# A change to a kernel

A Trainium2 kernel in Tile. Each change is traced through the code before it is run; then its result is given, and at the end why.

## The inputs

From the reference program:

~~~python
D_MODEL = 1024
BATCH = 1
SEQ = 512
DEPTH = 2
CHUNK = 64
N_A_LAYERS = DEPTH // 2
N_B_LAYERS = DEPTH - N_A_LAYERS
A_HEADS = 8
A_KEY_DIM = 128
A_VAL_DIM = D_MODEL // A_HEADS
A_FORGET_DIM = A_HEADS * A_KEY_DIM
A_IN_DIM = 2 * A_FORGET_DIM + 2 * D_MODEL
B_HEADS = 16
B_HEAD_DIM = D_MODEL // B_HEADS
B_DIM = B_HEADS * B_HEAD_DIM
B_PAST_CHUNKS = 8
B_BAND = (B_PAST_CHUNKS + 1) * CHUNK
REL_CLIP = 256
N_REL = REL_CLIP + CHUNK
FFN_DIM = -(-8 * D_MODEL // (3 * 256)) * 256
NORM_EPS = 1e-6
N_MOD = 6
MASK_VALUE = -1e30
MIN_FORGET = 1e-30
DEPTH_2 = 1
D_INNER = D_MODEL
M_WIDTH = D_INNER // 2
M_HEADS = 4
M_HEAD_DIM = M_WIDTH // M_HEADS
H_WIDTH = D_INNER - M_WIDTH
H_GROUPS = 8
HYENA_ORDER = 2
N_DIR = 2
CHUNK_2 = 128
FILTER_EMB = 33
FILTER_HIDDEN = 64
N_SIN = 3
DECAY_TARGET = 1e-2
FAST_DECAY_PCT = 0.3
SLOW_DECAY_PCT = 1.5
D_FF = 4 * D_MODEL
N_GATE = 2 * N_DIR * M_HEADS
EPS = 1e-6
OFF_MQ = 0
OFF_MK = OFF_MQ + M_WIDTH
OFF_HV = OFF_MK + M_WIDTH
def setup_inputs(seed=0):
    out = dict(first_inputs(seed))
    for name, value in second_inputs(seed + 1).items():
        if name != "x":
            out[name + "_2"] = value
    return out
def setup_inputs(seed=0):
    import zlib
    import numpy as np
    out = dict(_drawn_inputs(seed))
    spreads = {}
    factors = {'norm_mix': 6.774,
     'norm_ffn': 4.657,
     'a_out_norm': 7.838,
     'kv_norm': 8.0,
     'b_rel_bias': 2.927}
    for name, (base, spread) in spreads.items():
        noise = np.random.default_rng([zlib.crc32(name.encode()), seed]).standard_normal(out[name].shape)
        drawn = base * np.exp(spread * noise) if base else spread * noise
        out[name] = __import__('jax').numpy.asarray(drawn.astype(out[name].dtype))
    for name, factor in factors.items():
        out[name] = (out[name] * factor).astype(out[name].dtype)
    return out
~~~

## The kernel

This version passes the check below. Parts that the changes do not touch are left out, as marked.

~~~python
from contextlib import ExitStack, contextmanager
import numpy as np
import concourse.bass as bass
import concourse.tile as tile
from concourse import mybir
F32 = mybir.dt.float32
F32R = mybir.dt.float32r
U8 = mybir.dt.uint8
AF = mybir.ActivationFunctionType
ALU = mybir.AluOpType
PSUM = bass.MemoryType.PSUM
T = 512
NC8 = 8
PLACES = 15
RAW = 4
LOW = 2
SQP = 0
FO, FO2, MP = -1, -1, 0
PATIENCE = 150.0
HORIZON = 0.0
HP, HO = 2, 0
PACE = 2500.0
ALL = slice(0, T)
HALF = (slice(0, 256), slice(256, 512))
TS8 = [slice(i * 128, i * 128 + 128) for i in range(8)]
TS = TS8[:4]
# ... lines 27 to 79 left out
def prep(inp):
# ... lines 81 to 83 left out
    mod = np.concatenate([a["mod_w"][0], a["kv_mod_w"], a["mod_w"][1]], axis=1)
# ... lines 85 to 114 left out
    qq, mm = np.arange(128)[:, None], np.arange(512)[None, :]
# ... lines 116 to 122 left out
    for blk, src in enumerate((0, 8, 4, 12)):
# ... lines 124 to 172 left out
        self.w, self.r, self.by = {}, {}, {}
        self.table = 0
        self.held = []
# ... lines 176 to 183 left out
        ps = dims[0][0] or 1
        lo = hi = ap.offset % ps
        for st, n in dims[1:]:
# ... lines 187 to 201 left out
        name, ps, lo, hi = g
# ... lines 203 to 249 left out
        for name, ps, lo, hi in op.ins + op.outs:
            w, by = self._arr(self.w, name, ps)[lo:hi], self._arr(self.by, name, ps)[lo:hi]
            s = max(s, (w - self.SAME[op.eng] * (by == code)).max())
        for name, ps, lo, hi in op.outs:
# ... lines 254 to 257 left out
        name, ps, lo, hi = self.region(ap)
# ... lines 259 to 261 left out
        for name, ps, lo, hi in op.ins:
            a = self._arr(self.r, name, ps)[lo:hi]
            np.maximum(a, end + op.hold, out=a)
        for name, ps, lo, hi in op.outs:
# ... lines 266 to 398 left out
    def tile(self, shape, dt, name=None, tag=None, bufs=1):
        if tag is None:
            return self.pool.tile(shape, dt, name=name)
        old = self.given.setdefault(tag, [])
        if len(old) >= bufs:
            self.plan.flush(old[-bufs])
        t = self.pool.tile(shape, dt, tag=tag, bufs=bufs, name=name)
        if len(old) >= bufs:
            self.plan.follow(old[-bufs], t)
        old.append(t.tensor.name)
        return t
# ... lines 410 to 426 left out
class Kern:
    def __init__(self, ctx, tc, I, out, stop=None):
        self.ctx, self.tc, self.I, self.out, self.stop = ctx, tc, I, out, stop
# ... lines 430 to 435 left out
        self.wp = pool("w")
        self.ps = pool("ps", space=PSUM)
# ... lines 438 to 441 left out
        self.uh = t([128, 8, T], F32R, name="uh")
        self.ul = t([128, 8, T], F32R, name="ul")
# ... lines 444 to 448 left out
        self.ident = t([128, 128], F32, name="ident")
# ... lines 450 to 460 left out
    def pool(self, name, **k):
        with self.tc.tile_pool(name=name, bufs=1, **k) as p:
# ... lines 463 to 469 left out
        for k in range(0, 8, 4):
            self.nc.sync.dma_start(out=self.h[:, k:k + 4, :], in_=xT[:, k:k + 4, :])
    def V(self, name, i=None):
        a, b = VEC[name]
        return self.vec[:, a:b] if i is None else self.vec[:, a + i:a + i + 1]
    def t512(self, tag="t", bufs=4, dt=F32, n=T):
        return self.tmp.tile([128, n], dt, tag=tag, bufs=bufs, name=tag)
    def banks(self, n):
        if len(self.banks_free) < n:
            yield lambda: len(self.banks_free) >= n
        last = {i: float(self.plan.last_use(x)) if x else 0.0 for i, x in self.banks_free.items()}
        take = sorted(last, key=last.get)[:n]
        for i in take:
            del self.banks_free[i]
        yield last[take[-1]]
        out = []
        for i in take:
            b = self.ps.tile([128, T], F32, tag=f"b{i}", bufs=1, name=f"b{i}")
            self.bank_of[b.tensor.name] = i
            out.append(b)
        return out
    def free(self, *bs):
        for b in bs:
            self.banks_free[self.bank_of.pop(b.tensor.name)] = b.tensor.name
    def st(self):
        return self.ps.tile([128, T], F32, tag="st", bufs=1, name="st")
    def spawn(self, gen, prio=1, oprio=0):
        j = Job(gen, prio, oprio)
        self.jobs.append(j)
        return j
# ... lines 500 to 536 left out
        if not all(j.done for j in jobs):
# ... lines 538 to 554 left out
    def place(self, dt):
        i = min(self.places, key=lambda i: self.plan.last_use(self.places[i]) if self.places[i] else 0.0)
        del self.places[i]
        return self.wp.tile([128, 1024], dt, tag=f"w{i}", bufs=1, name="w"), i
    def give(self, t, i):
        self.places[i] = t.tensor.name
    def load(self):
        while self.n_dma < len(self.ent) and len(self.places) > 2 + self.reserve and len(self.raws) < RAW:
            kind, src, key = self.ent[self.n_dma]
# ... lines 564 to 569 left out
        for n, (kind, src, key) in enumerate(self.ent):
# ... lines 571 to 594 left out
        for _ in range(n):
# ... lines 596 to 609 left out
    def split(self, src, hi, lo):
        nc = self.nc
        nc.scalar.activation(out=hi, in_=src, func=AF.Copy)
        nc.vector.tensor_tensor(out=lo, in0=src, in1=hi.bitcast(F32), op=ALU.subtract)
    def mod_block(self, key, raw):
        nc = self.nc
        s, kc, jp = key
# ... lines 617 to 648 left out
    def mod(self, i):
        return self.mods[:, i * 8:i * 8 + 8]
    def mm3(self, ps, wh, wl, xh, xl, first, last):
        mm = self.nc.tensor.matmul
        mm(ps, lhsT=wh, rhs=xh, start=first, stop=False)
        mm(ps, lhsT=wh, rhs=xl, start=False, stop=False)
        mm(ps, lhsT=wl, rhs=xh, start=False, stop=last)
    def unit_mm(self, ps, u, off, kcs, xh, xl, sl, flag=None):
        hi, lo = u
        for i, kc in enumerate(kcs):
# ... lines 659 to 665 left out
        ps, = yield from self.banks(1)
# ... lines 667 to 729 left out
    def sq_add(self, src, acc, first, scale=1.0, eng=None):
# ... lines 731 to 740 left out
    def col(self, n=4):
        return self.tmp.tile([128, 8], F32, tag="col", bufs=8, name="col")[:, :n]
    def col_sums(self, acc, sl, sel=None):
        ps = self.st()
        sel = self.ones[:, 0:1] if sel is None else sel
        tiles, g = range(sl.start // 128, sl.stop // 128), sel.shape[1]
        for j, i in enumerate(tiles):
            self.nc.tensor.matmul(ps[:, j * g:j * g + g], lhsT=acc[:, TS[i]], rhs=sel, start=True, stop=True)
        return ps[:, :len(tiles) * g]
    def col_rsqrt(self, x, out, scale=1.0 / 1024):
        self.nc.scalar.activation(out=out, in_=x, func=AF.Sqrt, scale=scale, bias=self.eps)
        self.nc.vector.reciprocal(out, out)
    def spread(self, ps, col, groups=1):
        for j in range(col.shape[1] // groups):
            n = 128 // groups
            for g in range(groups):
                c = col[:, j * groups + g:j * groups + g + 1].to_broadcast([128, n])
                self.nc.tensor.matmul(ps[g * n:g * n + n, TS[j]], lhsT=c, rhs=self.ident, start=True, stop=True)
    def token_rms(self, sq, scale, sel=None):
        g = 1 if sel is None else sel.shape[1]
        c = self.col(4 * g)
        self.col_rsqrt(self.col_sums(sq, ALL, sel), c, scale)
        yield [c]
        ps, = yield from self.banks(1)
        self.spread(ps, c, g)
        return ps
    def make_u(self, r, sl, s, b, uh, ul, pace=None):
        nc = self.nc
        n = sl.stop - sl.start
        prev = None
        for kc in range(9):
            if pace:
                yield "pace"
            t = None
            if kc < 8:
                t = self.t512()[:, :n]
                nc.vector.scalar_tensor_tensor(out=t, in0=self.h[:, kc, sl], scalar=s[:, kc:kc + 1],
                                               in1=r, op0=ALU.mult, op1=ALU.mult)
                nc.scalar.activation(out=uh[:, kc, sl], in_=t, func=AF.Identity, bias=b[:, kc:kc + 1])
            if prev is not None:
                nc.vector.scalar_tensor_tensor(out=ul[:, kc - 1, sl], in0=prev, scalar=b[:, kc - 1:kc],
                                               in1=uh[:, kc - 1, sl].bitcast(F32), op0=ALU.add, op1=ALU.subtract)
            prev = t
# ... lines 784 to 788 left out
        sl = HALF[half]
# ... lines 790 to 794 left out
        ps, = yield from self.banks(1)
# ... lines 796 to 815 left out
    def ffn(self, l, chains, g, after_norm, extra=None):
        nc = self.nc
        nxt = {}
# ... lines 819 to 824 left out
        for p, (c0, c1) in enumerate(FFN_PARTS):
            m0 = c0
            if p == 0:
                pss = yield from self.first_group([("fi", l, m) for m in (0, 22, 1, 23)], chains, self.uh, self.ul)
# ... lines 829 to 831 left out
            for m in range(m0, c1):
                pg = yield from self.full_unit(("fi", l, m), self.uh, self.ul)
                pu = yield from self.full_unit(("fi", l, m + 22), self.uh, self.ul)
                act(m - c0, pg, pu)
            keys = [("fo", l, p, mo) for mo in range(8)]
            if p < len(FFN_PARTS) - 1:
                yield from self.out_gemm(keys, range(c1 - c0), self.bh, self.bl, self.resid(g(), None))
                continue
            stats = self.t512("nacc", 1)
            def after(half):
# ... lines 842 to 847 stand in the diff
            mk8 = hp.tile([128, 8, 128], U8, name="mk8")
            for i in range(2):
                t = self.t512()
# ... lines 851 to 856 stand in the diff
                if h % 4 < 2:
                    return self.h[:, 4 * (h % 4) + "qfkg".index(n), :]
                return hp.tile([128, T], F32, tag=f"{n}{h % 4}", bufs=1, name=n)
            def ev_q(h, ps):
# ... lines 861 to 863 left out
                ev["q", h] = q
            def ev_z(h, ps):
# ... lines 866 to 868 left out
                nc.scalar.activation(out=k, in_=ps, func=AF.Sigmoid, scale=-1.0)
# ... lines 870 to 880 left out
            def do_v(pair):
                pss = yield from self.tok_pair("av", pair)
                if pair > 1:
                    yield from self.wait(*heads[:2 * pair - 2])
                if pair % 2:
                    vh = hp.tile([128, 4, 256], F32R, tag="vh", bufs=1, name="vh")
                    vl = hp.tile([128, 4, 256], F32R, tag="vl", bufs=1, name="vl")
                else:
                    vh, vl = (x[:, 6:8, :].rearrange("p a (b c) -> p (a b) c", b=2) for x in (self.bh, self.bl))
                for tt in range(4):
                    self.split(pss[tt][:, :256], vh[:, tt, :], vl[:, tt, :])
                self.free(*pss)
                ev["v", 2 * pair] = ev["v", 2 * pair + 1] = (vh, vl)
            pss = yield from self.first_group([("aq", 0), ("az", 0), ("ag", 0)], chains, self.uh, self.ul)
            ev_q(0, pss[0])
# ... lines 896 to 902 stand in the diff
                    if h > 3:
                        yield from self.wait(heads[h - 4])
# ... lines 905 to 911 stand in the diff
            yield from self.out_gemm([("aoA", m) for m in range(8)], range(5), self.bh, self.bl,
                                     self.resid(g1, None), flag="ao")
            yield from self.wait(*heads)
        return (yield from self.tail("aoB", g1, then_next))
    def tail(self, key, g1, then_next):
        stats = self.t512("nacc", 1)
        nxt = {}
        def after(half):
            nxt[half] = self.spawn(self.norm_half(stats, half, then_next), -1, -1)
        yield from self.proj_tail(key, (5, 6, 7), self.resid(g1, stats), after)
        return nxt
    def tok_pair(self, key, pair):
        mm = self.nc.tensor.matmul
        pss = None
        for half in range(2):
# ... lines 927 to 929 left out
            for i in range(4):
# ... lines 931 to 933 left out
                for tt in range(4):
                    ts, o = TS[tt], pss[tt][:, :256]
                    mm(o, lhsT=self.uh[:, kc, ts], rhs=hi[:, ws], start=kc == 0, stop=False)
                    mm(o, lhsT=self.uh[:, kc, ts], rhs=lo[:, ws], start=False, stop=False)
                    mm(o, lhsT=self.ul[:, kc, ts], rhs=hi[:, ws], start=False, stop=kc == 7)
            self.done(u)
        return pss
    def lower_bound(self, hp):
        nc = self.nc
        a = self.V("a_lb")
        sm = hp.tile([128, 8], F32, name="sm")
        lb = hp.tile([128, 8], F32, name="lb")
        oml = hp.tile([128, 8], F32, name="oml")
        nc.vector.tensor_tensor(out=sm, in0=a, in1=a, op=ALU.subtract)
        nc.scalar.activation(out=sm, in_=sm, func=AF.Exp)
        nc.vector.reciprocal(lb, sm)
        nc.vector.tensor_tensor(out=sm, in0=sm, in1=lb, op=ALU.mult)
# ... lines 951 to 957 stand in the diff
        vc = TS[h % 2]
        mm, tt = nc.tensor.matmul, nc.vector.tensor_tensor
        if h > 1:
            yield from self.wait(heads[h - 2])
        at = hp.tile([128, 4, 128], F32, tag="at", bufs=2, name="at")
        yield [q, k]
        ps, = yield from self.banks(1)
        for i in range(4):
            mm(ps[:, TS[i]], lhsT=k[:, TS[i]], rhs=q[:, TS[i]], start=True, stop=True)
        qf = q
        tt(out=qf, in0=q, in1=f, op=ALU.mult)
        tt(out=at, in0=ps.rearrange("p (i t) -> p i t", i=4), in1=self.ident.unsqueeze(1).to_broadcast([128, 4, 128]),
# ... lines 970 to 998 left out
        x = self.t512()[:, :384].rearrange("p (i t) -> p i t", i=3)
        tsc = nc.vector.tensor_scalar
        tsc(out=x[:, 0, :], in0=qf[:, TS[3]], scalar1=dt[:, 2:3], scalar2=None, op0=ALU.mult)
        tsc(out=x[:, 1, :], in0=qf[:, TS[2]], scalar1=dt[:, 1:2], scalar2=None, op0=ALU.mult)
        tsc(out=x[:, 2, :], in0=x[:, 0, :], scalar1=dt[:, 1:2], scalar2=None, op0=ALU.mult)
        yield [x]
        pa, pb = yield from self.banks(2)
        for ps, c, i, b in ((pa, 0, 0, qf[:, TS[1]]), (pa, 1, 0, x[:, 1, :]), (pa, 2, 0, x[:, 2, :]),
                            (pa, 3, 2, qf[:, TS[3]]), (pb, 0, 1, qf[:, TS[2]]), (pb, 1, 1, x[:, 0, :])):
            mm(ps[:, TS[c]], lhsT=k[:, TS[i]], rhs=b, start=True, stop=True)
        if not self.rows_free:
# ... lines 1010 to 1028 stand in the diff
        for i in range(4):
            c0 = min(i * 128, 256)
            self.mm3(po[:, c0:], vh[:, i, vc], vl[:, i, vc], rows[i][0], rows[i][1], i == 0, i == 3)
        self.rows_free = True
        sq = self.t512("hs", 2)
        nc.scalar.activation(out=sq, in_=po, func=AF.Square)
        yield [sq]
        pr = yield from self.token_rms(sq, 1.0 / 128)
        r = self.t512("hs", 2)
        nc.scalar.activation(out=r, in_=pr, func=AF.Copy)
        self.free(pr)
        tt(out=r, in0=po, in1=r, op=ALU.mult)
        self.free(po)
        nc.vector.scalar_tensor_tensor(out=r, in0=r, scalar=self.V("a_out_norm", 0), in1=g, op0=ALU.mult, op1=ALU.mult)
        if h > 5:
            yield from self.wait(heads[h - 1])
        self.split(r, self.bh[:, h, :], self.bl[:, h, :])
        self.flags.add(("ao", h))
    def tok_major(self, key, nhalf, xh, xl, evict):
        mm = self.nc.tensor.matmul
# ... lines 1049 to 1064 left out
    def attention(self, ukv, chains, mix1, g1, then_next):
# ... lines 1066 to 1070 left out
        def kev(p, ps):
            for e, t in enumerate((self.bh, self.bl)):
                a, c = slice(64 * e, 64 * e + 64), slice(64 - 64 * e, 128 - 64 * e)
                self.split(ps[a, :], t[a, p, :], t[c, p, :])
# ... lines 1075 to 1078 left out
        mj = self.spawn(mix1(), 0)
# ... lines 1080 to 1082 left out
        yield from self.tok_major("kv", 2, ukh, ukl, lambda c, tt, ps: nc.scalar.activation(
            out=v[:, tt, c * 512:c * 512 + 512], in_=ps, func=AF.Copy))
        yield from self.wait(mj)
# ... lines 1086 to 1091 stand in the diff
                    b = self.t512("hs", 2)
                    nc.gpsimd.dma_start(out=b, in_=self.I["rbias"][h])
                    bias[h] = b
            load_bias(0)
            load_bias(1)
            heads = []
            for p in range(8):
                ps = yield from self.full_unit(("bq", p), self.uh, self.ul)
                if p:
                    yield from self.flag("scored", 2 * p - 1)
                for e in range(2):
                    sl = slice(64 * e, 64 * e + 64)
                    for r in (sl, slice(64 - 64 * e, 128 - 64 * e)):
                        nc.scalar.activation(out=qz[e][0][r, :], in_=ps[sl, :], func=AF.Copy, scale=0.125)
                    nc.vector.scalar_tensor_tensor(out=qz[e][1][sl, :], in0=ps[sl, :], scalar=0.125,
                                                   in1=qz[e][0][sl, :].bitcast(F32), op0=ALU.mult, op1=ALU.subtract)
                self.free(ps)
# ... lines 1109 to 1122 stand in the diff
        if h >= 2:
            yield from self.flag("transposed", h - 2)
        k, rows_e = (self.bh, self.bl)[e][:, p, :], slice(64 * e, 64 * e + 64)
        b = bias.pop(h)
        pr = [ap.tile([128, (j + 1) * 128], F32, tag=f"p{j}", bufs=2, name="pr") for j in range(4)]
        st = ap.tile([128, 16], F32, tag="st", bufs=3, name="st")
        mx, sm = st[:, 0:4], st[:, 4:8]
        for j in (3, 2, 1, 0):
            w = (j + 1) * 128
            n = max(w, 256)
            yield [qz[0], qz[1], k, b]
            ps, = yield from self.banks(1)
            mm(ps[:, :n], lhsT=qz[0][:, TS[j]], rhs=k[:, :n], start=True, stop=False)
            mm(ps[:, :n], lhsT=qz[1][rows_e, TS[j]], rhs=k[rows_e, :n], start=False, stop=True)
            nc.vector.tensor_tensor_reduce(out=pr[j], in0=ps[:, :w], in1=b[:, 512 - w:], scale=1.0, scalar=-3e38,
# ... lines 1138 to 1140 left out
        load_bias(h + 2)
        nc.vector.tensor_scalar(out=st[:, 8:12], in0=mx, scalar1=-1.0, scalar2=None, op0=ALU.mult)
        for j in (3, 2, 1, 0):
# ... lines 1144 to 1172 stand in the diff
        po, = yield from self.banks(1)
        for i in range(4):
            c0 = min(i * 128, 256)
            w = vs[:, i, :, :].rearrange("p x d -> p (x d)")
            mm(po[:, c0:], lhsT=w, rhs=rows[i][0], start=i == 0, stop=False)
            mm(po[:, c0:], lhsT=w, rhs=rows[i][1], start=False, stop=i == 3)
        self.flags.add(("pv", h))
        o = pair["o"]
        a, c = slice(64 * e, 64 * e + 64), slice(64 - 64 * e, 128 - 64 * e)
        nc.scalar.activation(out=o[a, :], in_=po[c, :], func=AF.Copy)
        nc.vector.tensor_tensor(out=o[a, :], in0=po[a, :], in1=o[a, :], op=ALU.add)
        self.free(po)
        if e == 1:
            self.split(o, self.bh[:, p, :], self.bl[:, p, :])
            self.flags.add(("bo", p))
    def filters(self, fp):
        nc, I = self.nc, self.I
        mm = nc.tensor.matmul
        pos = fp.tile([33, T], F32, name="pos")
        fw = fp.tile([128, 256 + 2048], F32, name="fw")
        win = fp.tile([128, 4, T], F32, name="win")
        fb = fp.tile([1, 1024], F32, name="fb")
# ... lines 1195 to 1201 left out
        def gen():
            sml = self.small
            ts, stt = nc.vector.tensor_scalar, nc.vector.scalar_tensor_tensor
            abh, abl = (x[:, 4:8, :].rearrange("p (o x) t -> p o x t", o=2) for x in (self.uh, self.ul))
            cur = pos
            for i in range(3):
                kk, n = 33 if i == 0 else 64, 128 if i == 2 else 64
                nxt = fp.tile([n, T], F32, tag=f"a{i}", bufs=1, name="a")
                for sl in HALF:
                    yield [cur[:, sl], fw]
                    ps, = yield from self.banks(1)
                    mm(ps[:n, :256], lhsT=fw[:kk, i * 64:i * 64 + n], rhs=cur[:kk, sl], start=True, stop=True)
                    a, k = nxt[:, sl], self.t512()[:n, :256]
                    ts(out=a, in0=ps[:n, :256], scalar1=sml[:n, i:i + 1], scalar2=sml[:n, 3 + i:4 + i],
                       op0=ALU.add, op1=ALU.mult)
                    self.free(ps)
                    ts(out=k, in0=a, scalar1=0.15915494309189535, scalar2=12582912.0, op0=ALU.mult, op1=ALU.add)
                    ts(out=k, in0=k, scalar1=-12582912.0, scalar2=None, op0=ALU.add)
                    for cst in (6.28125, 0.0019353071795864769):
# ... lines 1221 to 1223 left out
                cur = nxt
                if i == 0:
                    w4 = fw[:, 256:].rearrange("p (d o c) -> p d o c", d=2, o=2)
                    for o in range(2):
                        for x in range(2):
                            t = self.t512()
# ... lines 1230 to 1242 left out
            def impulse(o, x):
                for lt in range(4):
# ... lines 1245 to 1258 left out
                    self.split(t, self.bh[:, 4 * x + lt, :], self.bl[:, 4 * x + lt, :])
                if o and x:
                    self.flags.add(("impulses",))
            def spectrum(o, x):
                for kt in range(2):
                    eo = []
                    for par in range(2):
                        yield [self.bl[:, 4 * x + 2 * par + 1, :], dft[x][1]]
                        ps, = yield from self.banks(1)
                        for i in range(2):
                            lt = 2 * par + i
                            c = slice(lt * 256 + kt * 128, lt * 256 + kt * 128 + 128)
                            self.mm3(ps, dft[x][0][:, c], dft[x][1][:, c], self.bh[:, 4 * x + lt, :],
                                     self.bl[:, 4 * x + lt, :], i == 0, i == 1)
                        eo.append(ps)
                    e = self.t512()
                    nc.scalar.activation(out=e, in_=eo[0], func=AF.Copy)
                    for s in range(2):
                        d = fp.tile([128, T], F32, tag="d", bufs=3, name="d")
                        a, b, op = e, eo[1], ALU.subtract
                        if s == 0:
                            op = ALU.add
# ... lines 1281 to 1313 left out
        ps, = yield from self.banks(1)
# ... lines 1315 to 1317 left out
        for kc in range(8):
# ... lines 1319 to 1335 left out
        tt = nc.vector.tensor_tensor
        held = yield from self.borrow(4, F32R)
# ... lines 1338 to 1407 left out
    def group_norm(self, src, out, scale, w, sel=None):
        nc = self.nc
        sq = self.t512()
        nc.scalar.activation(out=sq, in_=src, func=AF.Square)
        yield [sq]
        r = yield from self.token_rms(sq, scale, sel)
        nc.vector.scalar_tensor_tensor(out=out, in0=src, scalar=w, in1=r, op0=ALU.mult, op1=ALU.mult)
        self.free(r)
    def mixed(self, src, kc):
        self.split(src, self.bh[:, kc, :], self.bl[:, kc, :])
        self.flags.add(("wo", kc))
    def gate_rows(self, mp, ps):
        nc = self.nc
        tt = nc.vector.tensor_tensor
        R = lambda n: mp.tile([64, T], F32, name=n)
        e, F = self.t512()[:64, :], self.t512()[:64, :]
        gs = self.t512()
        tt(out=gs, in0=ps, in1=self.rr, op=ALU.mult)
        self.free(ps)
        nc.scalar.activation(out=gs, in_=gs, func=AF.Identity, bias=self.small[:, 6:7])
        x, self.gA, self.gE = self.t512("hs", 2)[:64, :], R("gA"), R("gE")
        nc.scalar.activation(out=x, in_=gs[64:128, :], func=AF.Copy)
        nc.scalar.activation(out=e, in_=x, func=AF.Abs)
        nc.scalar.activation(out=e, in_=e, func=AF.Exp, scale=-1.0)
        nc.scalar.activation(out=e, in_=e, func=AF.Ln, bias=self.ones[:64, 0:1])
        nc.vector.scalar_tensor_tensor(out=x, in0=x, scalar=0.0, in1=e, op0=ALU.min, op1=ALU.subtract)
        one = self.ones[:, 0:1]
        dirs = ((slice(0, 32), slice(None)), (slice(32, 64), slice(None, None, -1)))
        for pr, rv in dirs:
            nc.vector.tensor_tensor_scan(out=F[pr, rv], data0=one[pr, :].to_broadcast([32, T]), data1=x[pr, rv],
                                         initial=0.0, op0=ALU.mult, op1=ALU.add)
        tt(out=x, in0=gs[0:64, :], in1=F, op=ALU.subtract)
        for pr, rv in dirs:
            nc.vector.tensor_tensor_scan(out=self.gA[pr, rv], data0=x[pr, rv], data1=x[pr, rv], initial=0.0,
                                         op0=ALU.max, op1=ALU.max)
        tt(out=self.gE, in0=F, in1=self.gA, op=ALU.add)
        nc.scalar.activation(out=self.gE, in_=self.gE, func=AF.Exp, scale=-1.0)
        self.aT = mp.tile([128, 4, 64], F32, name="aT")
        yield [x]
        p2 = self.st()
        for b in range(4):
# ... lines 1449 to 1455 stand in the diff
        S = ml.tile([128, 4, T], F32, tag="S", bufs=1, name="S")
        for i in range(4):
            yield [qk[1], qk[3]]
            ps, = yield from self.banks(1)
            self.mm3(ps, qk[2][:, TS[i]], qk[3][:, TS[i]], qk[0], qk[1], True, True)
            nc.scalar.activation(out=S[:, i, :], in_=ps, func=AF.Copy)
            self.free(ps)
        self.flags.add(("S", hh))
        hs = [ml.tile([128, T], F32, tag=f"hs{d}", bufs=1, name="hs") for d in range(2)]
        pd = None
        for d in range(2):
            r = 32 * d + hh
            sel = self.ident[:64, r:r + 1].to_broadcast([64, 128])
            yield [self.gA]
            ab, = yield from self.banks(1)
            mm(ab, lhsT=sel, rhs=self.gA, start=True, stop=True)
            rows = []
            for n, i in enumerate((0, 1, 2, 3) if d == 0 else (3, 2, 1, 0)):
# ... lines 1474 to 1485 stand in the diff
                dg = t[:, 0:128] if d == 0 else t[:, w - 128:w]
                sg = 1 if d == 0 else -1
                nc.gpsimd.affine_select(out=dg, in_=dg, pattern=[[sg, 128]], compare_op=ALU.is_ge, fill=0.0, base=0,
                                        channel_multiplier=-sg)
                tt(out=t[:, :w], in0=t[:, :w], in1=S[:, i, c0:c0 + w], op=ALU.mult)
                o = c0 - p0
                self.split(t[:, :w], rh[:, o:o + w], rl[:, o:o + w])
                rows.append((i, p0, wp, rh, rl))
            self.free(ab)
            yield [rl]
            if pd is None:
                pd, po = yield from self.banks(2)
            else:
                po, = yield from self.banks(1)
# ... lines 1500 to 1512 left out
        tt(out=dn, in0=dn, in1=self.gE, op=ALU.max)
# ... lines 1514 to 1527 left out
        tt(out=hs[0], in0=hs[0], in1=hs[1], op=ALU.add)
        tt(out=hs[0], in0=hs[0], in1=og, op=ALU.mult)
        yield from self.group_norm(hs[0], out, 1.0 / 128, self.V("mln", hh))
    def second(self, chains):
# ... lines 1532 to 1536 left out
        for sl in HALF:
# ... lines 1538 to 1543 left out
        with self.pool("m2") as mp:
# ... lines 1545 to 1562 left out
            heads = []
            def finish(hh, held):
                yield from self.wait(heads[hh])
                yield from self.flag("conv", 1, 3)
                t, i = held
                self.mixed(t[:, 512 * (hh % 2):512 * (hh % 2) + 512], hh)
                if hh % 2:
                    self.give(t, i)
# ... lines 1571 to 1576 stand in the diff
                    if hh:
                        yield from self.flag("S", hh - 1)
                    qk = [ml.tile([128, T], F32R, tag=f"qk{i}", bufs=1, name="qk") for i in range(4)]
                    sc = 128.0 ** -0.5
                    for x, ps in ((0, qps), (1, kps)):
                        t = self.t512()
                        self.conv_evict(4 * x + hh, ps, t)
                        nc.scalar.activation(out=t, in_=t, func=AF.Silu)
                        if x == 0:
                            self.split(t, qk[0], qk[1])
                        else:
                            nc.scalar.activation(out=qk[2], in_=t, func=AF.Copy, scale=sc)
                            nc.vector.scalar_tensor_tensor(out=qk[3], in0=t, scalar=sc, in1=qk[2].bitcast(F32),
                                                           op0=ALU.mult, op1=ALU.subtract)
                    if hh % 2 == 0:
# ... lines 1592 to 1594 left out
                        vh = ml.tile([128, 4, 256], F32R, tag="vh", bufs=1, name="vh")
                        vl = ml.tile([128, 4, 256], F32R, tag="vl", bufs=1, name="vl")
                        for i in range(4):
                            s = self.rT[:, i:i + 1]
                            nc.scalar.activation(out=vh[:, i, :], in_=pss[i][:, :256], func=AF.Copy, scale=s)
                            nc.vector.scalar_tensor_tensor(out=vl[:, i, :], in0=pss[i][:, :256], scalar=s,
                                                           in1=vh[:, i, :].bitcast(F32), op0=ALU.mult, op1=ALU.subtract)
                        self.free(*pss)
                    ps = yield from unit(("mo", hh))
                    if heads:
                        yield from self.wait(heads[-1])
                    og = self.t512("hs", 2)
                    nc.vector.tensor_tensor(out=og, in0=ps, in1=self.rr, op=ALU.mult)
                    self.free(ps)
                    nc.scalar.activation(out=og, in_=og, func=AF.Sigmoid)
# ... lines 1610 to 1616 stand in the diff
                        self.spawn(gates(1), 3)
                yield from self.wait(gen)
                zst.close()
                yst = ExitStack()
                y = yst.enter_context(self.pool("yp", side="right")).tile([128, 8, T], F32, name="y")
                ev = lambda m, ps, sl: nc.scalar.activation(out=y[:, m, sl], in_=ps, func=AF.Copy)
                yield from self.out_gemm([("woA", m) for m in range(8)], (4, 5, 6, 7, 0), self.bh, self.bl, ev, flag="wo")
# ... lines 1624 to 1626 left out
    def mlp(self, y):
        nc, tc = self.nc, self.tc
        tt, stt = nc.vector.tensor_tensor, nc.vector.scalar_tensor_tensor
        with self.pool("mlp") as pp:
# ... lines 1631 to 1635 left out
            nxt = {}
# ... lines 1637 to 1669 left out
            for p, (c0, c1) in enumerate(MLP_PARTS):
# ... lines 1671 to 1684 left out
                def ev(m, ps, sl):
# ... lines 1686 to 1691 left out
                def fin_half(half):
                    sl = HALF[half]
                    yield [st1[:, sl]]
                    c, hs = self.col(2), slice(2 * half, 2 * half + 2)
# ... lines 1696 to 1712 left out
        I = self.I
# ... lines 1714 to 1737 left out
        for p, (c0, c1) in enumerate(MLP_PARTS):
# ... lines 1739 to 1742 left out
        I = self.I
        e = []
        for p, (c0, c1) in enumerate(FFN_PARTS):
# ... lines 1746 to 1754 left out
    def main(self):
        nc, tc, I = self.nc, self.tc, self.I
# ... lines 1757 to 1782 left out
        def to_ffn(l):
            def then(sl, r, c):
                if l not in cols:
                    cols[l] = self.scale_cols(self.mod(4 if l == 0 else 12), self.V(f"norm_ffn{l}"), f"s_ffn{l}")
                yield from self.make_u(r, sl, cols[l], self.mod(3 if l == 0 else 11), self.uh, self.ul, PACE)
            return then
        chains = yield from self.hgrn(first, self.mod(2), to_ffn(0))
# ... lines 1790 to 1796 left out
        ukh = pool.tile([128, 8, T], F32R, name="ukh")
        ukl = pool.tile([128, 8, T], F32R, name="ukl")
        keep = {}
        def to_kv(sl, r, c):
            if "s" not in keep:
                keep["s"] = self.scale_cols(self.mod(7), self.V("kv_norm"), "s_kv")
                keep["r"] = pool.tile([128, T], F32, name="r")
            nc.scalar.activation(out=keep["r"][:, sl], in_=r, func=AF.Copy)
            yield from self.make_u(r, sl, keep["s"], self.mod(6), ukh, ukl, PACE)
        def mix1():
            s = self.scale_cols(self.mod(9), self.V("norm_mix1"), "s_mix1")
            yield from self.make_u(keep["r"], ALL, s, self.mod(8), self.uh, self.ul, PACE)
        chains = yield from self.ffn(0, chains, lambda: self.mod(5), to_kv)
        yield from self.flag("mod", 6)
        yield from self.wait(*chains.values())
        if self.dbg("ffn0"):
            return
        self.modst.close()
        chains = yield from self.attention((ukh, ukl, ukp), chains, mix1, self.mod(10), to_ffn(1))
# ... lines 1816 to 1832 left out
        nc, tc, I = self.nc, self.tc, self.I
# ... lines 1834 to 1860 left out
def body(tc, I, out, stop=None):
# ... lines 1862 to 1881 left out
~~~

## The check

Each version is built for the chip and then run in the instruction-level simulator with its race detector on. The run must end, and the outputs must be finite and agree with the reference within bounds. A version can fail by a data race, a semaphore race, a deadlock, NaN or inf, wrong values, a read of memory that it has not written, or a refusal by the build. The simulator fills memory that was never written with NaN and refuses most reads of bytes that still belong to an earlier tile. Tile gives a tile its slot at its first write; tiles of one tag take their slots in the order in which the code first writes them, while other ready work may be reordered; a deadlock over slots is found when the kernel is built.

## Change 1, to the kernel above

~~~diff
--- before.py
+++ after.py
@@ -842,6 +842,14 @@
                 nxt[half] = self.spawn(self.norm_half(stats, half, after_norm), -1, -1)
             yield from self.out_gemm(keys, range(c1 - c0), self.bh, self.bl, self.resid(g(), stats, extra), after, 3)
         return nxt
+    def triangle(self, pool):
+        rows = []
+        for i in range(4):
+            c0 = min(i * 128, 256)
+            rows.append([pool.tile([128, T - c0], F32R, name=f"r{x}{i}") for x in "hl"])
+        for x in rows[3]:
+            self.nc.vector.memset(x[:, 0:128].bitcast(F32), 0.0)
+        return rows
     def hgrn(self, chains, g1, then_next):
         nc, tc = self.nc, self.tc
         with self.pool("hg") as hp:
@@ -851,6 +859,7 @@
                 nc.gpsimd.dma_start(out=t, in_=self.I["masks"][:, i * T:i * T + T])
                 nc.vector.tensor_copy(mk8[:, 4 * i:4 * i + 4, :].rearrange("p l t -> p (l t)"), t)
             lb, oml = self.lower_bound(hp)
+            rows = self.triangle(hp)
             ev = {}
             heads = []
             def buf(n, h):
@@ -896,7 +905,7 @@
             ev_z(0, pss[1])
             ev_g(0, pss[2])
             yield from do_v(0)
-            heads.append(self.spawn(self.hgrn_head(hp, mk8, 0, ev, heads)))
+            heads.append(self.spawn(self.hgrn_head(hp, mk8, 0, ev, heads, rows)))
             for h in range(1, 8):
                 for n, e in (("aq", ev_q), ("az", ev_z), ("ag", ev_g)):
                     ps = yield from self.full_unit((n, h), self.uh, self.ul)
@@ -905,7 +914,7 @@
                     e(h, ps)
                 if h % 2 == 0:
                     yield from do_v(h // 2)
-                heads.append(self.spawn(self.hgrn_head(hp, mk8, h, ev, heads)))
+                heads.append(self.spawn(self.hgrn_head(hp, mk8, h, ev, heads, rows)))
             yield from self.wait(*heads[:6])
             self.load_x()
             yield from self.flag("mod", 1)
@@ -951,7 +960,7 @@
         nc.vector.tensor_tensor(out=lb, in0=sm, in1=sm, op=ALU.subtract)
         nc.vector.tensor_scalar(out=oml, in0=lb, scalar1=-1.0, scalar2=1.0, op0=ALU.mult, op1=ALU.add)
         return lb, oml
-    def hgrn_head(self, hp, mk8, h, ev, heads):
+    def hgrn_head(self, hp, mk8, h, ev, heads, rows):
         nc = self.nc
         q, f, k, g = (ev.pop((n, h)) for n in "qfkg")
         vh, vl = ev.pop(("v", h))
@@ -1010,19 +1019,13 @@
             yield lambda: self.rows_free
         self.rows_free = False
         off = [pa[:, 0:384], pb[:, 0:256], pa[:, 384:512], None]
-        rows = []
         for i in range(4):
             c0 = min(i * 128, 256)
-            rh = hp.tile([128, T - c0], F32R, tag=f"rh{i}", bufs=1, name="rh")
-            rl = hp.tile([128, T - c0], F32R, tag=f"rl{i}", bufs=1, name="rl")
-            if i == 3:
-                nc.vector.memset(rh[:, 0:128].bitcast(F32), 0.0)
-                nc.vector.memset(rl[:, 0:128].bitcast(F32), 0.0)
+            rh, rl = rows[i]
             dg = slice(i * 128 - c0, i * 128 - c0 + 128)
             self.split(at[:, i, :], rh[:, dg], rl[:, dg])
             if i < 3:
                 self.split(off[i], rh[:, (i + 1) * 128 - c0:], rl[:, (i + 1) * 128 - c0:])
-            rows.append((rh, rl))
         self.free(pa, pb)
         yield [rl]
         po, = yield from self.banks(1)
@@ -1086,6 +1089,7 @@
         ukpool.close()
         with self.pool("at") as ap:
             qz = [[ap.tile([128, T], F32R, name=f"qz{e}{x}") for x in range(2)] for e in range(2)]
+            rows = self.triangle(ap)
             bias = {}
             def load_bias(h):
                 if h < 16:
@@ -1109,14 +1113,14 @@
                 pair = {}
                 for e in range(2):
                     h = 2 * p + e
-                    heads.append(self.spawn(self.att_head(ap, h, qz[e], v, bias, load_bias, pair)))
+                    heads.append(self.spawn(self.att_head(ap, h, qz[e], v, bias, load_bias, pair, rows)))
             yield from self.flag("mod", 5)
             yield from self.out_gemm([("boA", m) for m in range(8)], range(5), self.bh, self.bl,
                                      self.resid(g1, None), flag="bo")
             yield from self.wait(*heads)
         vst.close()
         return (yield from self.tail("boB", g1, then_next))
-    def att_head(self, ap, h, qz, v, bias, load_bias, pair):
+    def att_head(self, ap, h, qz, v, bias, load_bias, pair, rows):
         nc = self.nc
         mm = nc.tensor.matmul
         p, e = h // 2, h % 2
@@ -1144,29 +1148,26 @@
             nc.scalar.activation(out=pr[j], in_=pr[j], func=AF.Exp, bias=st[:, 8 + j:9 + j], accum_out=sm[:, j:j + 1])
         yield [pr[0], sm]
         nc.vector.reciprocal(st[:, 12:16], sm)
-        for j in range(4):
+        for j in range(3):
             nc.vector.tensor_scalar(out=pr[j], in0=pr[j], scalar1=st[:, 12 + j:13 + j], scalar2=None, op0=ALU.mult)
+        nc.scalar.activation(out=pr[3], in_=pr[3], func=AF.Copy, scale=st[:, 15:16])
         yield [pr[3]]
         if h:
             yield from self.flag("pv", h - 1)
-        rows = []
         for i in range(4):
             c0 = min(i * 128, 256)
-            rh = ap.tile([128, T - c0], F32R, tag=f"rh{i}", bufs=1, name="rh")
-            rl = ap.tile([128, T - c0], F32R, tag=f"rl{i}", bufs=1, name="rl")
+            rh, rl = rows[i]
             ps, = yield from self.banks(1)
             for j in range(i, 4):
                 nc.tensor.transpose(ps[:, (j - i) * 128:(j - i + 1) * 128], pr[j][:, TS[i]], self.ident)
             o0 = i * 128 - c0
-            if i == 3:
-                nc.vector.memset(rh[:, 0:128].bitcast(F32), 0.0)
-                nc.vector.memset(rl[:, 0:128].bitcast(F32), 0.0)
             self.split(ps[:, :512 - i * 128], rh[:, o0:], rl[:, o0:])
             self.free(ps)
-            rows.append((rh, rl))
         self.flags.add(("transposed", h))
         vs = ap.tile([128, 4, 2, 64], F32R, tag="vs", bufs=1, name="vs")
-        self.split(v[:, :, h * 64:h * 64 + 64], vs[:, :, 0, :], vs[:, :, 1, :])
+        vv = v[:, :, h * 64:h * 64 + 64]
+        nc.scalar.activation(out=vs[:, :, 0, :], in_=vv, func=AF.Copy)
+        nc.gpsimd.tensor_tensor(out=vs[:, :, 1, :], in0=vv, in1=vs[:, :, 0, :].bitcast(F32), op=ALU.subtract)
         if e == 0:
             pair["o"] = self.t512("nacc", 1)
         yield [rl, vs]
@@ -1449,7 +1450,7 @@
             nc.tensor.transpose(p2[:, b * 64:b * 64 + 64], x[:, TS[b]], self.ident[:64, :64])
         nc.vector.tensor_copy(self.aT.rearrange("p b r -> p (b r)"), p2[:, :256])
         self.flags.add(("rows",))
-    def mlstm_head(self, ml, hh, qk, vh, vl, og, out):
+    def mlstm_head(self, ml, wts, hh, qk, vh, vl, og, out):
         nc = self.nc
         mm, tt = nc.tensor.matmul, nc.vector.tensor_tensor
         vc = TS[hh % 2]
@@ -1474,12 +1475,9 @@
                 w = 512 - n * 128
                 wp = max(w, 256)
                 c0, p0 = (512 - w, 512 - wp) if d == 0 else (0, 0)
-                rh = ml.tile([128, wp], F32R, tag=f"rh{n}", bufs=1, name="rh")
-                rl = ml.tile([128, wp], F32R, tag=f"rl{n}", bufs=1, name="rl")
+                rh, rl = wts[n]
                 if wp > w:
-                    zc = slice(0, 128) if d == 0 else slice(128, 256)
-                    nc.vector.memset(rh[:, zc].bitcast(F32), 0.0)
-                    nc.vector.memset(rl[:, zc].bitcast(F32), 0.0)
+                    rh, rl = wts[3 + d]
                 t = self.t512()
                 nc.scalar.activation(out=t[:, :w], in_=ab[:, c0:c0 + w], func=AF.Exp, scale=-1.0,
                                      bias=self.aT[:, i, r:r + 1])
@@ -1571,6 +1569,10 @@
                     self.load()
             ends = []
             with self.pool("ml") as ml:
+                wts = [[ml.tile([128, w], F32R, name="wts") for _ in range(2)] for w in (512, 384, 256, 256, 256)]
+                for d in range(2):
+                    for x in wts[3 + d]:
+                        nc.vector.memset(x[:, d * 128:d * 128 + 128].bitcast(F32), 0.0)
                 for hh in range(4):
                     qps = yield from unit(("wc", hh))
                     kps = yield from unit(("wc", 4 + hh))
@@ -1610,7 +1612,7 @@
                     if hh % 2 == 0:
                         held, = yield from self.borrow(1, F32)
                     out = held[0][:, 512 * (hh % 2):512 * (hh % 2) + 512]
-                    heads.append(self.spawn(self.mlstm_head(ml, hh, qk, vh, vl, og, out)))
+                    heads.append(self.spawn(self.mlstm_head(ml, wts, hh, qk, vh, vl, og, out)))
                     ends.append(self.spawn(finish(hh, held)))
                     if hh == 0:
                         yield from gates(0)
~~~

### Trace

1. The diff in order.
 - `triangle`: allocates eight F32R tiles, widths 512, 384, 256, 256 twice, names `rh0`..`rl3`. Zeroes columns 0:128 of the two i = 3 tiles.
 - `hgrn` and `hgrn_head`: `rows` is built once in pool `hg`, handed to eight heads. The per-head tiles and memsets go.
 - `attention` and `att_head`: the same in pool `at` for sixteen heads.
 - `pr[3]` is scaled on ScalarE. The `vs` low half is computed on GpSimd.
 - `mlstm_head` and `second`: ten tiles `wts` in pool `ml`, zeroed bands in pairs 3 and 4, handed to four heads.

2. `triangle` names. Each call is `pool.tile([128, T - c0], F32R, name=f"r{x}{i}")` with no tag. The wrapper passes an untagged request on as `self.pool.tile(shape, dt, name=name)`, in a pool made with `bufs=1`. The names are rh0, rl0, rh1, rl1, rh2, rl2, rh3, rl3: eight different names, so nothing is shared even when the tag falls back to the name. Bytes per partition are 2 × (2048 + 1536 + 1024 + 1024) = 11264, equal to the removed tags. No growth.

3. `triangle` indices. For i = 0, c0 = 0, dg = 0:128, off part 128:512, 384 wide, matching `pa[:, 0:384]`. For i = 1, c0 = 128, dg = 0:128, off part 128:384, 256 wide. For i = 2, c0 = 256, dg = 0:128, off part 128:256. For i = 3, c0 = 256, dg = 128:256, and 0:128 is the zero band. No head writes 0:128 of pair 3, so the one memset covers all eight heads. Every column the mm3 reads is written.

4. Does reuse across hgrn heads race? Head h + 1 splits into `rh` after `yield lambda: self.rows_free`, set again after head h's `mm3` lines are issued. The write follows the reads in program order, and the dependence tracking of a tile's accesses gives the write-after-read wait. The old slot release ordered the same pair; the tracked access now does. Closed.

5. Attention rows. The guard is `yield from self.flag("pv", h - 1)`, and `("pv", h)` is added after the eight matmuls reading rows. For i = 0, o0 = 0 and the split writes 0:512. For i = 1, o0 = 0, 384 wide. For i = 2, o0 = 0, 256 wide. For i = 3, o0 = 128, 128 wide, beside the zeroed band. `yield [rl, vs]` still finds `rl` bound to pair 3. In order, tracked, complete.

6. `nc.scalar.activation(out=pr[3], in_=pr[3], func=AF.Copy, scale=st[:, 15:16])`. Column 15 is 12 + 3, the reciprocal of sum 3, written by `nc.vector.reciprocal(st[:, 12:16], sm)`. The loop `range(3)` scales the other three. The Trainium skill (ScalarE: Activation LUTs) allows a per-partition scale operand. The value is the same product.

7. GpSimd subtract: `in0=vv`, `in1=vs[:, :, 0, :]`, out `vs[:, :, 1, :]`. `v` is an SBUF tile used by the same split before, `vs` comes from `ap`, so no PSUM operand appears. The first half is written by the ScalarE copy before and is a tracked read. Both operands are [128, 4, 64]. Legal and ordered.

8. `wts` selection. For n = 0, 1, 2 the widths are wp = 512, 384, 256, and pairs 0, 1, 2 have those widths. For n = 3, w = 128, wp = 256, so `wts[3 + d]`. For d = 0, c0 = 384, p0 = 256, o = 128; the zero band needed is 0:128, and the memset with d = 0 gives 0:128. For d = 1, c0 = p0 = 0, o = 0; the band is 128:256, and the memset gives 128:256. The indices agree.

9. `wts` slots. The line is `[[ml.tile([128, w], F32R, name="wts") for _ in range(2)] for w in (512, 384, 256, 256, 256)]`. That is ten calls, no tag, all with the one name `wts`, in a pool with `bufs=1`. Do they get ten slots? The default tag is the name, so loop tiles share it. Every other untagged tile printed has its own name (`qz{e}{x}`, `r{x}{i}`, `gA`, `gE`, `sm`, `lb`, `oml`), while repeated names such as `qk`, `rh`, `vh` carry a tag. So the ten tiles share one slot of 2048 bytes.

10. Following that slot. First writes are the memsets, in order: `wts[3][0]`, `wts[3][1]`, `wts[4][0]`, `wts[4][1]`. The first takes the slot. It is released only after its last accessor, which is in head 3, d = 0, n = 3. The second memset, on `wts[3][1]`, needs the slot, so it waits for that release.

11. Can the release come? In head 0, d = 0, n = 3, the product is `mm3(..., rh, rl, ...)`: matmul 1 reads `wts[3][0]`, matmul 2 reads `wts[3][1]`, matmul 3 reads `wts[3][0]` again, and matmuls complete in program order. Matmul 2 needs `wts[3][1]` written, by its memset and by the split's `rl`. So the release of `wts[3][0]` waits on matmul 3, which waits on matmul 2, which waits on the memset of `wts[3][1]`, which waits on the release. The cycle is closed. Heads 0 to 3 also need `wts[0][0]` and others live together with it, which only adds cycles.

12. Could another ordering escape? Tiles of one tag are first written in code order, and the allocation lasts for the pool's life, so no reordering gives two of the ten tiles the slot at once. The wrapper's `flush` and `follow` run only for tagged requests, so they do not touch these ten.

13. Weighing. The `hg` and `at` parts close: distinct names, complete writes, tracked reuse. The `wts` indices close too. The fault is the shared slot of the ten equal names, present on every schedule and found while slots are assigned, before any value is computed. A deadlock over slots is forecast, at the build; the remaining doubt is only whether an untagged request takes its tag from the name.

Verdict before the run: it deadlocks (chance of passing: 5 in 100).

### Result

The version deadlocked.

~~~text
DeadlockException: Deadlock detected!
Tile wts_12170 (needed by I-12174, InstMemset from kernel.py::393) is waiting for a slot of tag 'wts' (without tag= or offset=, a tile's tag is its name) of pool 'ml' (bufs=1); all of that tag's slots are held by wts_12169.
If the tiles on a line above must be live at the same time, raise bufs= for their tag or give some of them another tag.
  line 1879, in kernel: with _tile.TileContext(nc) as tc:
~~~

## Trying a fix

Step 9 found this fault, and steps 10 and 11 its cycle: the message's wts_12170, wanted by memset I-12174, waits on wts_12169 for the one slot of tag `wts` in pool `ml`. Each of the ten long-lived tiles needs a name of its own; `triangle` already names its eight apart.

~~~diff
--- before.py
+++ after.py
@@ -1570,5 +1570,6 @@
             ends = []
             with self.pool("ml") as ml:
-                wts = [[ml.tile([128, w], F32R, name="wts") for _ in range(2)] for w in (512, 384, 256, 256, 256)]
+                wts = [[ml.tile([128, w], F32R, name=f"wts{n}{x}") for x in range(2)]
+                       for n, w in enumerate((512, 384, 256, 256, 256))]
                 for d in range(2):
                     for x in wts[3 + d]:
~~~

Ten names give ten slots, so no memset waits for another tile's release. Reuse stays ordered: each head is spawned after `self.wait(heads[-1])`, and within a head the first direction's products are likely issued before the second's splits. The new risk is space: 13312 bytes per partition against 11264 for the removed tags, 2048 more, with the remaining room in left-out lines. A pass is likely. Chance of passing: 82 in 100.

The patched version passed the check.

The run confirms that ten names end the slot deadlock and that the extra 2048 bytes per partition fit; the patched version was not run on a chip. The patch cures the fault, adds no order and keeps all of the change. "each head is spawned after `self.wait(heads[-1])`" is false for head 0: the wait stands under `if heads:`. The first-before-second order of the directions stands in left-out lines; only the right values of the passing run speak for it.

## Why change 1 failed

The rule that decides the case is that an untagged tile takes its name as its tag; the message states it, and with `bufs=1` equal names mean one slot. Before the change, `tag=f"rh{n}"` and `tag=f"rl{n}"` gave the two halves of a pair a slot each. The printed `self.split(t[:, :w], rh[:, o:o + w], rl[:, o:o + w])` needs both halves live, since its subtraction reads `rh` and writes `rl`.

On a chip. The build stops while the instructions are being ordered, so no program exists and nothing reaches a chip.

The trace in hindsight. Step 9 decided it, and the message settles the doubt kept in step 13. Step 12 is false where it says "the allocation lasts for the pool's life": a slot is released after its tile's last accessor, as step 10 itself has it. The cycle does not need the false words. Steps 10 and 11 rest on the `mm3` over `rows` in `mlstm_head`, which is left out; the printed `split` already closes the cycle. Step 7 calls `v` an SBUF tile, and its allocation is left out. The patched version's pass does show that the check accepts that operand.

To carry over. When per-use tagged tiles are replaced by tiles allocated once in a list, check that each call has its own name or tag, or enough `bufs`. Without a tag the name is the tag, and tiles that must be live at the same time cannot share a single slot.
